# A change to a kernel

A Trainium2 kernel in raw Bass for eight cores. Each change is traced through the code before it is run; then its result is given, and at the end why.

## The inputs

From the reference program:

~~~python
D_MODEL = 1024
BATCH = 32
SEQ = 256
DEPTH = 4
DEC_BATCH = 2
DEC_SEQ = 2048
PAST_LEN = 256
GRID_W = 64
N_HEADS = 8
HEAD_DIM = 64
ATTN_WIDTH = N_HEADS * HEAD_DIM
CONV_WIDTH = D_MODEL // 2
CONV_K = 3
D_FF = 4 * D_MODEL
WIN_R = 8
WIN_C = 16
Q_BLOCK = 128
IN_COLS = 3 * ATTN_WIDTH + 3 * CONV_WIDTH + 2 * D_MODEL
SPLIT_POINTS = (ATTN_WIDTH, 2 * ATTN_WIDTH, 3 * ATTN_WIDTH,
                3 * ATTN_WIDTH + CONV_WIDTH, 3 * ATTN_WIDTH + 2 * CONV_WIDTH,
                3 * ATTN_WIDTH + 3 * CONV_WIDTH, 3 * ATTN_WIDTH + 3 * CONV_WIDTH + D_MODEL)
SCALE = HEAD_DIM ** -0.5
ALPHA = (2.0 * DEPTH) ** 0.25
BETA = (8.0 * DEPTH) ** -0.25
LN_EPS = 1e-5
def setup_inputs(seed: int = 0) -> dict:
    key = jax.random.key(seed)
    ks = jax.random.split(key, 32)
    n = jax.random.normal
    f32 = jnp.float32
    d = D_MODEL
    return {
        'x_prompt': n(ks[0], (BATCH, SEQ, d), f32),
        'x_sample': n(ks[1], (DEC_BATCH, DEC_SEQ, d), f32),
        'cache_k': n(ks[2], (DEC_BATCH, DEPTH, N_HEADS, PAST_LEN, HEAD_DIM), f32),
        'cache_v': n(ks[3], (DEC_BATCH, DEPTH, N_HEADS, PAST_LEN, HEAD_DIM), f32),
        'c': n(ks[4], (DEC_BATCH, d), f32),
        'c_ctx': n(ks[5], (d,), f32),
        'w_mod': n(ks[6], (DEPTH, d, 6 * d), f32) * (0.5 * d ** -0.5),
        'b_mod': n(ks[7], (DEPTH, 6 * d), f32) * 0.01,
        'w_in': n(ks[8], (DEPTH, d, IN_COLS), f32) * d ** -0.5,
        'rpb': n(ks[9], (DEPTH, N_HEADS, 2 * WIN_R - 1, 2 * WIN_C - 1), f32) * 0.5,
        'conv_w': n(ks[10], (DEPTH, CONV_K, CONV_WIDTH), f32) * CONV_K ** -0.5,
        'conv_b': n(ks[11], (DEPTH, CONV_WIDTH), f32) * 0.01,
        'w_attn_proj': n(ks[12], (DEPTH, ATTN_WIDTH, d), f32) * ATTN_WIDTH ** -0.5,
        'w_conv_proj': n(ks[13], (DEPTH, CONV_WIDTH, d), f32) * CONV_WIDTH ** -0.5,
        'w_o': n(ks[14], (DEPTH, d, d), f32) * (BETA * d ** -0.5),
        'ln1_g': 1.0 + 0.01 * n(ks[15], (DEPTH, d), f32),
        'ln1_b': 0.01 * n(ks[16], (DEPTH, d), f32),
        'w1': n(ks[17], (DEPTH, d, D_FF), f32) * d ** -0.5,
        'b1': 0.01 * n(ks[18], (DEPTH, D_FF), f32),
        'w2': n(ks[19], (DEPTH, D_FF, d), f32) * (BETA * D_FF ** -0.5),
        'b2': 0.01 * n(ks[20], (DEPTH, d), f32),
        'ln2_g': 1.0 + 0.01 * n(ks[21], (DEPTH, d), f32),
        'ln2_b': 0.01 * n(ks[22], (DEPTH, d), f32),
    }
~~~

## The kernel

This version passes the check below. Parts that the changes do not touch are left out, as marked.

~~~python
import numpy as np
from contextlib import ExitStack
import concourse.bass as bass
import concourse.mybir as mybir
from concourse.bass_utils import run_bass_kernel_spmd
F32 = mybir.dt.float32
BF16 = mybir.dt.bfloat16
AF = mybir.ActivationFunctionType
ALU = mybir.AluOpType
D = 1024
DEPTH = 4
H = 8
HD = 64
DFF = 4096
INC = 5120
SCALE = HD ** -0.5
ALPHA = (2.0 * DEPTH) ** 0.25
LN_EPS = 1e-5
EPS_P = LN_EPS / (ALPHA * ALPHA)
NEG = -30000.0
NCORES = 8
NKV = 2176
NFULL = 1984
NOUT = 1792
TS = (256, 768, 1280, 0, 1792)
TN = (512, 512, 512, 256, 192)
XOFF = (0, 4096, 8192, 12288, 14336)
ZW = 2032
EZ = 1806
TOP_ROWS = 18
JW = {0: (0, 2), 1: (0, 4), 2: (0, 6), 3: (0, 8), 4: (0, 8), 5: (2, 8), 6: (4, 8), 7: (6, 8)}
TO = {3: 0, 4: 8, 0: 16, 2: 18, 1: 24, 6: 28, 7: 32, 5: 34}
TO_EDGE = {4: 40, 5: 48}
NBLK = 56
QBLK = 14
UNITS = ("A0", "A1", "A2", "A3", "A4", "A5", "U0", "U1", "U2", "U3", "G0", "G1", "G2", "G3", "G4", "G5", "G6", "B0", "B1", "M0", "M1", "M2")
UNITS_OF = {"k": ("A0", "A1"), "v": ("A4", "A2"), "q": ("A3", "A5"), "u": ("A0", "A1"), "cg": ("A4", "A2"),
            "ga0": ("A0", "A1"), "bg": ("A4", "A2"), "ap0": ("A3",), "ga1": ("B0", "B1"), "ap1": ("A5",),
            "gc0": ("A0", "A1"), "cp0": ("A3",), "gc1": ("A4", "A2"), "cp1": ("A5",), "wo": ("U0", "U1", "U2", "U3")}
W1_UNITS = (("A0", "A1", "A4", "A2"), ("U2", "U3", "G0", "G1"))
MOD_UNITS = ("G6", "M0", "M1", "M2")
MOD_AT = 3
W2_UNITS = (("A3", "A5", "U0", "U1"), ("G2", "G3", "G4", "G5"))
NPB, NPT, NSC = 5, 6, 6
DVE_TILES = (2, 3)
SEMS = (("pe_out", "act_out", "dve_out", "pool_out", "const_in", "kv_x_in", "kctx_in", "vctx_in", "mask0", "mask1", "y_out")
        + tuple(f"x_in{t}" for t in range(5)) + tuple(f"spill{t}" for t in range(4))
        + tuple(f"stage{k}" for k in range(NSC)) + tuple("w_" + u for u in UNITS))
CO = {}
# ... lines 50 to 54 left out
NCONST = _at
class Counts:
    def __init__(self, sems, table):
        self.sems, self.table = sems, table
        self.reached, self.events = {}, {}
    def sig(self, sem, *names, by=1):
        self.reached[sem] = self.reached.get(sem, 0) + by
        for n in names:
            self.events[n] = (sem, self.reached[sem])
        return self.sems[sem], by
    def at(self, *name):
        if self.table is None:
            return self.sems["pe_out"], 1
        sem, value = self.table[name]
        return self.sems[sem], value
class Ring:
    def __init__(self, n):
        self.n, self.order, self.place = n, [], {}
    def take(self, *name):
        self.place[name] = len(self.order)
        self.order.append(name)
    def slot(self, *name):
        return self.place[name] % self.n
    def before(self, *name):
        k = self.place[name] - self.n
        return self.order[k] if k >= 0 else None
class Places:
    def __init__(self):
        self.last, self.had, self.where = {}, {}, {}
        self.turn = 0
    def take(self, places, *name):
        self.where[name] = tuple(places)
        self.had[name] = [self.last[p] for p in places if p in self.last]
        for p in places:
            self.last[p] = name
    def rotate(self, *name):
        self.take((self.turn % 7,), *name)
        self.turn += 1
def full_tiles(l):
    return (0, 1, 2, 3, 4) if l == 0 else (0, 1, 2, 3)
def kv_tiles(l):
    return ((0, 512), (1, 512), (2, 512), (3, 256)) + (((4, 384),) if l == 0 else ((4, 256),) if l == 1 else ())
def z_tiles(l):
    return ((0, 512), (1, 512), (2, 512), (3, 256)) + (((4, 224),) if l == 0 else ((4, 32),) if l == 1 else ())
# ... lines 99 to 132 left out
def beats(l):
# ... lines 134 to 148 left out
    for b in range(len(steps)):
        between.append(units[upto * len(units) // total:(upto + share[b]) * len(units) // total])
        upto += share[b]
    return steps, between
def mlp_items(l):
    return [(g, t) for g in range(4) for t in full_tiles(l)]
def mod_halves(l, k):
    j = k - MOD_AT
    return (j // 2, j % 2) if l + 1 < DEPTH and 0 <= j < 24 else None
def plan():
    bank, unit = Places(), Places()
    R = {"p": Ring(NPB), "pt": Ring(NPT), "sc": Ring(NSC)}
    for g in range(4):
# ... lines 162 to 164 left out
    def use(l, w):
        for kh, u in enumerate(UNITS_OF[w]):
            unit.take((u,), w, l, kh)
    def sums(l, which, t):
        bank.rotate("sum", l, which, t)
        bank.rotate("sq", l, which, t)
    def scratch(l, which, t):
        for n in ("mean", "rstd", "nmr"):
            R["sc"].take(n, l, which, t)
# ... lines 174 to 186 left out
    for l in range(DEPTH):
        tiles = full_tiles(l)
        last = tiles[-1]
# ... lines 190 to 244 left out
        for n, t in enumerate(tiles):
            for oc in range(8):
# ... lines 247 to 249 left out
                bank.rotate("wo", l, t, oc)
        def w1(g, t, norm=None):
            for fc in range(8):
                if norm is not None and fc == 4:
                    sums(l, 1, norm)
                    scratch(l, 1, norm)
                bank.rotate("w1", l, g, t, fc)
                R["pt"].take("w1", l, g, t, fc)
        items = mlp_items(l)
# ... lines 259 to 264 left out
            use(l + 1, "k")
            use(l + 1, "v")
            use(l + 1, "q")
        def mod_half(k):
            m = mod_halves(l, k)
            if m:
                unit.take((MOD_UNITS[(2 * m[0] + m[1]) % 4],), "mod", l + 1, *m)
                if m[1] == 0:
                    bank.take((7,), "mod", l + 1, m[0])
        w1(*items[0], last)
        for k, (g, t) in enumerate(items):
            if k + 1 < len(items):
                w1(*items[k + 1])
            mod_half(2 * k)
            for oc in range(8):
                if g == 3 and t != tiles[0] and oc == 4:
                    sums(l, 2, tiles[tiles.index(t) - 1])
                    scratch(l, 2, tiles[tiles.index(t) - 1])
                bank.rotate("w2", l, g, t, oc)
# ... lines 284 to 288 left out
def emit(table):
    nc = bass.Bass("TRN2", target_bir_lowering=False)
    def din(name, shape, dt=F32):
        return nc.dram_tensor(name, list(shape), dt, kind="ExternalInput").ap()
    def dout(name, shape):
        return nc.dram_tensor(name, list(shape), F32, kind="ExternalOutput").ap()
# ... lines 295 to 310 left out
    xs_d = [nc.dram_tensor(f"xs{t}", [128, 8 * TN[t]], F32).ap() for t in range(4)]
    es = ExitStack()
    def sb(name, shape, dt):
        return es.enter_context(nc.sbuf_tensor(name, list(shape), dt))
    X = sb("X", [128, 15872], F32)
    HM = sb("HM", [128, 8, NKV], BF16)
    GK = sb("GK", [128, 14336], BF16)
    ZB = sb("ZB", [128, 8192], BF16)
    QB = sb("QB", [128, 8192], BF16)
    RING = [sb(f"RG{i}", [128, 2048], BF16) for i in range(6)]
    SCR = sb("SCR", [128, NSC * 512], F32)
    PT = [sb(f"PT{i}", [128, 512], BF16) for i in range(NPT)]
    KCX = sb("KCX", [128, 4, 256], BF16)
    VCX = sb("VCX", [128, 1536], BF16)
    MODV = sb("MODV", [128, 2, 48, 2], F32)
    DER = sb("DER", [128, 7, 2, 8], F32)
    CST = sb("CST", [128, NCONST], F32)
    ONES = sb("ONES", [128, 128], BF16)
    SCB = sb("SCB", [128, 8, 2], BF16)
    EPSC = sb("EPSC", [128, 1], F32)
    PS = [es.enter_context(nc.psum_tensor(f"PS{i}", [128, 1024], F32)) for i in range(4)]
    sems = {n: es.enter_context(nc.semaphore("s_" + n)) for n in SEMS}
    XB = X[:, :].bitcast(BF16)
    SC = [SCR[:, 512 * i:512 * (i + 1)] for i in range(NSC)]
    MS = [X[:, 896 * i:896 * (i + 1)] for i in range(2)]
    EM = [XB[:, at_:at_ + 7168].rearrange("p (h f) -> p h f", h=2) for at_ in (3584, 24576)]
    V = XB[:, 10752:10752 + 13056].rearrange("p (c h f) -> p c h f", c=17, h=4)
    KT = GK[:, 0:8704].rearrange("p (h t) -> p h t", h=4)
    PB = [GK[:, 8704 + 1024 * i:8704 + 1024 * (i + 1)].rearrange("p (e n) -> p e n", e=2) for i in range(NPB)]
    GA = GK[:, :].rearrange("p (c t) -> p c t", c=8)
    GE = VCX[:, :].rearrange("p (c t) -> p c t", c=8)
    VCX4 = VCX[:, :].rearrange("p (c h f) -> p c h f", c=2, h=4)
    Z = ZB[:, 0:4 * ZW].rearrange("p (c w) -> p c w", c=4)
    HID = [ZB[:, 4096 * i:4096 * (i + 1)].rearrange("p (c n) -> p c n", c=8) for i in range(2)]
    QA = QB[:, 0:4 * NFULL].rearrange("p (h t) -> p h t", h=4)
    YS2 = QB[:, 0:4096].rearrange("p (c n) -> p c n", c=8)
    XK = QB[:, 0:3072].bitcast(F32).rearrange("p (c n) -> p c n", c=8)
    PLACE = {f"A{i}": RING[i][:, :] for i in range(6)}
# ... lines 349 to 352 left out
    C = Counts(sems, table)
    sig, at = C.sig, C.at
    bank, unit, R = plan()
    def ps(*name):
        b = bank.where[name][0]
        return PS[b // 2][:, (b % 2) * 512:(b % 2) * 512 + 512]
    def wunit(*name):
        return PLACE[unit.where[name][0]].rearrange("p (k n) -> p k n", k=4)
    def wsem(*name):
        return "w_" + unit.where[name][0]
# ... lines 363 to 370 left out
    WIN_COLS = {"q": 0, "k": 512, "v": 1024, "u": 1536, "bg": 2048, "cg": 2560, "ga0": 3072, "ga1": 3584, "gc0": 4096, "gc1": 4608}
    def vslot(chunk):
        return (chunk - 2) % 17
    def zview(cc, t, shift, n=None):
        if t == 4:
            return Z[:, cc, EZ + shift:EZ + shift + (n or 192)]
        if t == 3:
            return Z[:, cc, shift:shift + 256]
        b = 258 * (1 + 2 * t)
        return Z[:, cc, b:b + 516].rearrange("p (s w) -> p s w", w=258)[:, :, shift:shift + 256]
    def like_z(ap, t):
        return ap.rearrange("p (s w) -> p s w", w=256) if t < 3 else ap
    def tensor_program(e):
        def claim(*name):
            for freed in bank.had[name]:
                e.wait_ge(*at("psg_read", *freed))
        def group(name, n, halves, lhs, rhs, part=None, chunks=None):
            if not part:
                claim(*name)
            nk = 4 * len(halves)
            for kc in range(nk) if part is None else range(4 * part, 4 * part + 4):
                w = wunit(*halves[kc // 4])[:, kc % 4, :]
                if chunks:
                    e.wait_ge(*at(*chunks, kc))
                mm = e.matmul(ps(*name)[:, 0:n], lhsT=lhs(w, kc), rhs=rhs(w, kc), start=(kc == 0), stop=(kc == nk - 1))
            return mm
        def loaded(*halves):
            for w in halves:
                e.wait_ge(*at("w", *w))
        def mod_half_group(l, g, half):
            if half == 0:
                for kh in range(2):
                    e.wait_ge(*at("w", "mod", l, g, kh))
                claim("mod", l, g)
            for fl in (2 * half, 2 * half + 1):
                for kc in range(8):
                    mm = e.matmul(ps("mod", l, g)[:, 2 * fl:2 * fl + 2],
                                  lhsT=wunit("mod", l, g, kc // 4)[:, kc % 4, fl * 128:(fl + 1) * 128], rhs=SCB[:, kc, :],
                                  start=(kc == 0), stop=(kc == 7))
            if half:
                mm.then_inc(*sig("pe_out", ("w_read", "mod", l, g, 0), ("w_read", "mod", l, g, 1), ("psg", "mod", l, g)))
        def kv(l, t, n, last, norm):
            wk = [("k", l, 0), ("k", l, 1)]
            wv = [("v", l, 0), ("v", l, 1)]
# ... lines 415 to 418 left out
            for i in range(4):
                mm = group(("k", l, t, i), n, wk, lambda w, kc: w[:, i * 128:(i + 1) * 128], lambda w, kc: HM[:, kc, tok(t, n)],
                           chunks=("h", l, t) if t < 4 and i == 0 else None)
                mm.then_inc(*sig("pe_out", ("psg", "k", l, t, i), *([("w_read",) + w for w in wk] if last and i == 3 else [])))
            if norm is not None:
                ln_sums(l - 1, 2, norm)
            if t == 0:
                loaded(*wv)
            for i in range(n // 128):
                mm = group(("v", l, t, i), 512, wv, lambda w, kc: HM[:, kc, TS[t] + i * 128:TS[t] + (i + 1) * 128], lambda w, kc: w)
                mm.then_inc(*sig("pe_out", ("psg", "v", l, t, i),
                                 *([("w_read",) + w for w in wv] if last and i == n // 128 - 1 else [])))
        def q_group(l, hp, t, last):
            wq = [("q", l, 0), ("q", l, 1)]
            if hp == 0 and t == 0:
                loaded(*wq)
            mm = group(("q", l, hp, t), TN[t], wq, lambda w, kc: w[:, hp * 128:(hp + 1) * 128], lambda w, kc: HM[:, kc, tok(t)])
            mm.then_inc(*sig("pe_out", ("psg", "q", l, hp, t), *([("w_read",) + w for w in wq] if last else [])))
        def z_group(kind, l, cc, t, n, half, first, last):
            wz = [(kind, l, 0), (kind, l, 1)]
            if first:
                loaded(*wz)
            mm = group((kind, l, cc, t), n, wz, lambda w, kc: w[:, cc * 128:(cc + 1) * 128], lambda w, kc: HM[:, kc, tok(t, n)],
                       half)
            if half:
                mm.then_inc(*sig("pe_out", ("psg", kind, l, cc, t), *([("w_read",) + w for w in wz] if last else [])))
# ... lines 445 to 498 left out
        def gates(l):
            tiles = full_tiles(l)
            for rnd, (gn, pn) in enumerate((("ga", "ap"), ("gc", "cp"))):
                for half in range(2):
# ... lines 503 to 505 left out
                    for t in tiles:
                        n = TN[t]
                        end = t == tiles[-1]
                        for ol in range(4):
# ... lines 510 to 527 left out
                            mm = group((pn, l, t, oc), n, wp, lambda w, kc: w[:, ol * 128:(ol + 1) * 128],
                                       lambda w, kc: QA[:, kc, tok(t)] if rnd == 0 else zview(kc, t, 1))
                            mm.then_inc(*sig("pe_out", ("psg", pn, l, t, oc), *([("proj", l, rnd)] if end and oc == 7 else []),
                                             *([("w_read",) + w for w in wp] if end and ol == 3 else [])))
        def wo(l, t, last, norm):
            ww = [[("wo", l, ch * 2 + kh) for kh in range(2)] for ch in range(2)]
            if t == 0:
                loaded(*ww[0], *ww[1])
            e.wait_ge(*at("g1", l, t, 7))
            for oc in range(8):
                if norm is not None and oc == 4:
                    ln_sums(l, 1, norm)
                mm = group(("wo", l, t, oc), TN[t], ww[oc // 4], lambda w, kc: w[:, (oc % 4) * 128:(oc % 4) * 128 + 128],
                           lambda w, kc: g1v(t, kc))
                mm.then_inc(*sig("pe_out", ("psg", "wo", l, t, oc), *([("wo", l, t)] if oc == 7 else []),
                                 *([("w_read",) + w for w in ww[0] + ww[1]] if last and oc == 7 else [])))
        def ln_sums(l, which, t):
            n = TN[t]
            claim("sum", l, which, t)
            claim("sq", l, which, t)
            for c in range(8):
                e.wait_ge(*at("ys", l, which, t, c))
                ys = YS2[:, c, 0:n] if which == 2 else g1v(t, c)
                e.matmul(ps("sum", l, which, t)[:, 0:n], lhsT=ONES[:, :], rhs=HM[:, c, tok(t)], start=(c == 0), stop=(c == 7))
                mm = e.matmul(ps("sq", l, which, t)[:, 0:n], lhsT=ONES[:, :], rhs=ys, start=(c == 0), stop=(c == 7))
            mm.then_inc(*sig("pe_out", ("psg", "sum", l, which, t), ("psg", "sq", l, which, t)))
        def w1(l, g, t, last, norm=None):
            ww = [[("w1", l, g, ch * 2 + kh) for kh in range(2)] for ch in range(2)]
            if t == 0:
                loaded(*ww[0], *ww[1])
            for fc in range(8):
                if norm is not None and fc == 4:
                    ln_sums(l, 1, norm)
                mm = group(("w1", l, g, t, fc), TN[t], ww[fc // 4], lambda w, kc: w[:, (fc % 4) * 128:(fc % 4) * 128 + 128],
                           lambda w, kc: HM[:, kc, tok(t)], chunks=("h2", l, t) if g == 0 and fc == 0 else None)
                mm.then_inc(*sig("pe_out", ("psg", "w1", l, g, t, fc),
                                 *([("w_read",) + w for w in ww[0] + ww[1]] if last and fc == 7 else [])))
        def w2(l, g, t, k, last, norm):
            ww = [[("w2", l, g, ch * 2 + kh) for kh in range(2)] for ch in range(2)]
            if t == 0:
                loaded(*ww[0], *ww[1])
            e.wait_ge(*at("ff", l, g, t, 7))
            for oc in range(8):
                if norm is not None and oc == 4:
                    ln_sums(l, 2, norm)
                mm = group(("w2", l, g, t, oc), TN[t], ww[oc // 4], lambda w, kc: w[:, (oc % 4) * 128:(oc % 4) * 128 + 128],
                           lambda w, kc: HID[k % 2][:, kc, 0:TN[t]])
                mm.then_inc(*sig("pe_out", ("psg", "w2", l, g, t, oc), *([("ff_read", l, k)] if oc == 7 else []),
                                 *([("w_read",) + w for w in ww[0] + ww[1]] if last and oc == 7 else [])))
        def mod_half(l, k):
            m = mod_halves(l, k)
            if m:
                mod_half_group(l + 1, *m)
# ... lines 581 to 585 left out
        for l in range(DEPTH):
# ... lines 587 to 592 left out
                    q_group(l, hp, t, hp == 3 and t == tiles[-1])
            attention(l)
            gates(l)
            for n, t in enumerate(tiles):
                wo(l, t, n == len(tiles) - 1, tiles[n - 1] if n else None)
            items = mlp_items(l)
            w1(l, 0, tiles[0], False, tiles[-1])
            for k, (g, t) in enumerate(items):
                if k + 1 < len(items):
                    w1(l, *items[k + 1], items[k + 1][1] == tiles[-1])
                mod_half(l, 2 * k)
                w2(l, g, t, k, t == tiles[-1], tiles[tiles.index(t) - 1] if g == 3 and t != tiles[0] else None)
                mod_half(l, 2 * k + 1)
        ln_sums(DEPTH - 1, 2, full_tiles(DEPTH - 1)[-1])
    def scalar_program(e):
        def staged(name, n):
            freed = R["sc"].before(*name)
            if freed:
                if freed[0] in "kv":
                    e.wait_ge(*at("stg_out", *freed))
                else:
                    e.wait_ge(*at("sc_read", *freed))
            e.activation(out=sc(*name)[:, 0:n], in_=ps(*name)[:, 0:n], func=AF.Identity).then_inc(
                *sig("act_out", ("stg",) + name))
        def k_evict(l, t, i, n):
            name = ("k", l, t, i)
            e.wait_ge(*at("psg", *name))
            if t < 4:
                staged(name, n)
            e.activation(out=KT[:, i, tok(t, n)], in_=ps(*name)[:, 0:n], func=AF.Identity).then_inc(
                *sig("act_out", ("psg_read",) + name, ("k_in", l, "act")))
        def v_evict(l, t, i):
            name = ("v", l, t, i)
            e.wait_ge(*at("psg", *name))
            if t < 4:
                staged(name, 512)
            if (t, i) in ((0, 0), (1, 3)):
                x = 1 if t == 0 else 2
                e.wait_ge(*(at("spill", l - 1, x) if l else at("h", 0, x)))
            e.activation(out=V[:, vslot(TS[t] // 128 + i), :, :].rearrange("p h (s f) -> p h s f", s=3)[:, :, 0:3:2, :],
                         in_=ps(*name).rearrange("p (h s f) -> p h s f", h=4, s=2), func=AF.Identity).then_inc(
                *sig("act_out", ("psg_read",) + name, ("v_in", l, "act")))
        def load_em(l, hp, n):
            h, qt = n // 4, n % 4
            k = (l, hp * 2 + h, qt)
            e.wait_ge(*at("ms", *k))
            if n == 0 and hp <= 1:
                for x in ((0, 1), (3,))[hp]:
                    e.wait_ge(*(at("spill", l - 1, x) if l else at("h", 0, x)))
                if hp == 1 and l <= 1:
                    e.wait_ge(*at("h", l, 4))
            if n == 0 and hp >= 2:
                e.wait_ge(*at("em_read", l, hp - 2))
            e.activation(out=EM[hp % 2][:, h, qt * QBLK * 64:(qt + 1) * QBLK * 64], in_=MS[n % 2], func=AF.Exp).then_inc(
                *sig("act_out", ("ms_read",) + k, ("em", l, hp)))
# ... lines 648 to 710 left out
        def ybys(l, which, t, c):
            n = TN[t]
            e.wait_ge(*at("x_sum", l, which, t, c))
            if which == 1 and c == 0:
                e.wait_ge(*at("wo", l, t))
            if which == 2 and c == 0 and t != 0:
                ts = full_tiles(l)
                e.wait_ge(*at("psg", "sq", l, 2, ts[ts.index(t) - 1]))
            ys = YS2[:, c, 0:n] if which == 2 else g1v(t, c)
            e.activation(out=HM[:, c, tok(t)], in_=xt(t)[:, c, :], func=AF.Identity).then_inc(*sig("act_out"))
            e.activation(out=ys, in_=xt(t)[:, c, :], func=AF.Square).then_inc(*sig("act_out", ("ys", l, which, t, c)))
        def rstd(l, which, t):
            n = TN[t]
            buf = sc("rstd", l, which, t)
            e.wait_ge(*at("var", l, which, t))
            e.activation(out=buf[:, 0:n], in_=buf[:, 0:n], func=AF.Ln, bias=EPSC[:, 0:1], scale=1.0).then_inc(
                *sig("act_out", ("var_ln", l, which, t)))
            e.wait_ge(*at("var_ln", l, which, t))
            e.activation(out=buf[:, 0:n], in_=buf[:, 0:n], func=AF.Exp, scale=-0.5).then_inc(
                *sig("act_out", ("rstd", l, which, t)))
        def modulated(l, which, t, c):
            k, names = (3, ("h2", l, t)) if which == 1 else (0, ("h", l + 1, t))
            if which == 2 and l + 1 == DEPTH:
                return
            e.wait_ge(*at("x_norm", l, which, t, c))
            e.activation(out=HM[:, c, tok(t)], in_=xt(t)[:, c, :], func=AF.Identity, bias=der(k + 1, t, c),
                         scale=der(k, t, c)).then_inc(*sig("act_out", names + (c,), names))
        def square(l, k, fc):
            g, t = mlp_items(l)[k]
            if fc == 0 and k >= 2:
                e.wait_ge(*at("ff_read", l, k - 2))
            e.wait_ge(*at("relu", l, g, t, fc))
            e.activation(out=HID[k % 2][:, fc, 0:TN[t]], in_=pt("w1", l, g, t, fc)[:, 0:TN[t]], func=AF.Square).then_inc(
                *sig("act_out", ("ff", l, g, t, fc), ("pt_read", "w1", l, g, t, fc)))
        def mlp(l):
            tiles = full_tiles(l)
            nt = len(tiles)
            for n, t in enumerate(tiles):
                for c in range(8):
                    ybys(l, 1, t, c)
                    if n >= 2:
                        modulated(l, 1, tiles[n - 2], c)
                if n:
                    rstd(l, 1, tiles[n - 1])
            for c in range(8):
                square(l, 0, c)
                modulated(l, 1, tiles[nt - 2], c)
            rstd(l, 1, tiles[-1])
            for c in range(8):
                square(l, 1, c)
                modulated(l, 1, tiles[-1], c)
            items = mlp_items(l)
            for k, (g, t) in enumerate(items):
                n = tiles.index(t)
                end = k + 1 == len(items)
                if not end and k >= 1:
                    for c in range(8):
                        square(l, k + 1, c)
                        if g == 3 and n >= 2:
                            modulated(l, 2, tiles[n - 2], c)
                if g == 3:
                    for c in range(8):
                        ybys(l, 2, t, c)
                        if n >= 2 and end:
                            modulated(l, 2, tiles[n - 2], c)
                    if n:
                        rstd(l, 2, tiles[n - 1])
        def ln_tail(l):
            tiles = full_tiles(l)
            kvt = kv_tiles(l + 1) if l + 1 < DEPTH else ()
            for n in range(max(2, len(kvt))):
                if n == 1:
                    rstd(l, 2, tiles[-1])
                for c in range(10):
                    if c < 8 and n < len(kvt):
                        kv_evict(l + 1, n, c)
                    if c >= 2 and n < 2:
                        modulated(l, 2, tiles[len(tiles) - 2 + n], c - 2)
                if n < min(4, len(kvt)):
                    load_em(l + 1, 0, 2 * n)
                    load_em(l + 1, 0, 2 * n + 1)
        def kv_evict(l, n, c):
            kvt = kv_tiles(l)
            t, nk = kvt[n]
            if t in DVE_TILES:
                return
            if c < 4:
                k_evict(l, t, c, nk)
            elif c - 4 < nk // 128:
                v_evict(l, t, c - 4)
# ... lines 801 to 814 left out
    def vector_program(e):
        def mod_in(l, g):
            e.wait_ge(*at("psg", "mod", l, g))
            b0 = CO["bmod"] + l * 48 + g * 4
            e.tensor_tensor(out=MODV[:, l % 2, g * 4:g * 4 + 4, :], in0=ps("mod", l, g)[:, 0:8].rearrange("p (f k) -> p f k", k=2),
                            in1=CST[:, b0:b0 + 4].unsqueeze(2).to_broadcast([128, 4, 2]), op=ALU.add).then_inc(
                *sig("dve_out", ("modv", l, g), ("psg_read", "mod", l, g)))
        def modv(l, k):
            return MODV[:, l % 2, k * 8:(k + 1) * 8, :].rearrange("p c k -> p k c")
        def both(name, l):
            return CST[:, CO[name] + l * 8:CO[name] + (l + 1) * 8].unsqueeze(1).to_broadcast([128, 2, 8])
# ... lines 826 to 843 left out
        def derive_next(l):
            e.wait_ge(*at("modv", l, 3))
            e.tensor_scalar_add(out=DER[:, 0, :, :], in0=modv(l, 1), scalar1=1.0).then_inc(*sig("dve_out", ("sc1", l)))
            e.wait_ge(*at("sc1", l))
            if l == 0:
                e.tensor_scalar_add(out=DER[:, 1, :, :], in0=modv(l, 0), scalar1=0.0).then_inc(*sig("dve_out", ("der_h", l)))
            else:
                e.tensor_tensor(out=DER[:, 1, :, :], in0=DER[:, 0, :, :], in1=both("l2b", l - 1), op=ALU.mult).then_inc(
                    *sig("dve_out", ("b_sc1", l)))
                e.tensor_tensor(out=DER[:, 0, :, :], in0=DER[:, 0, :, :], in1=both("l2g", l - 1), op=ALU.mult).then_inc(
                    *sig("dve_out"))
                e.wait_ge(*at("b_sc1", l))
                e.tensor_tensor(out=DER[:, 1, :, :], in0=DER[:, 1, :, :], in1=modv(l, 0), op=ALU.add).then_inc(
                    *sig("dve_out", ("der_h", l)))
            e.wait_ge(*at("der_h", l))
# ... lines 859 to 923 left out
        def kv_evict(l):
            for t in DVE_TILES:
                n = TN[t]
                if l and t == 2:
                    e.wait_ge(*at("spill", l - 1, t))
                for w, i in [("k", i) for i in range(4)] + [("v", i) for i in range(n // 128)]:
                    name = (w, l, t, i)
                    cols = n if w == "k" else 512
                    freed = R["sc"].before(*name)
                    if freed:
                        e.wait_ge(*at(*(("stg_out",) if freed[0] in "kv" else ("sc_read",)), *freed))
                    e.wait_ge(*at("psg", *name))
                    e.tensor_copy(out=sc(*name)[:, 0:cols], in_=ps(*name)[:, 0:cols]).then_inc(*sig("dve_out", ("stg",) + name))
                    if w == "k":
                        e.tensor_copy(out=KT[:, i, tok(t)], in_=ps(*name)[:, 0:n]).then_inc(
                            *sig("dve_out", ("psg_read",) + name, ("k_in", l, "dve")))
                    else:
                        e.tensor_copy(out=V[:, vslot(TS[t] // 128 + i), :, :].rearrange("p h (s f) -> p h s f", s=3)[:, :, 0:3:2, :],
                                      in_=ps(*name).rearrange("p (h s f) -> p h s f", h=4, s=2)).then_inc(
                            *sig("dve_out", ("psg_read",) + name, ("v_in", l, "dve")))
# ... lines 944 to 958 left out
        def gates(l):
# ... lines 960 to 977 left out
            for half in range(2):
                for t in tiles:
                    n = TN[t]
                    for ol in range(4):
# ... lines 982 to 992 left out
                        e.tensor_tensor(out=g1v(t, oc), in0=g1v(t, oc), in1=tmp[:, 0:n], op=ALU.add).then_inc(
                            *sig("dve_out", ("g1", l, t, oc), ("pt_read", "gconv", l, t, oc)))
        def residual(l, which, name, t, oc, kind, after=None):
            if after:
                e.wait_ge(*at(*after))
            e.wait_ge(*at("psg", *name))
            e.scalar_tensor_tensor(out=xt(t)[:, oc, :], in0=ps(*name)[:, 0:TN[t]], scalar=der(kind, t, oc), in1=xt(t)[:, oc, :],
                                   op0=ALU.mult, op1=ALU.add).then_inc(
                *sig("dve_out", ("x_sum", l, which, t, oc), ("psg_read",) + name, ("x_acc",) + name))
        def ln_chain(l, which, t):
            n = TN[t]
            mean, var, sq = (sc(x, l, which, t)[:, 0:n] for x in ("mean", "rstd", "nmr"))
            for x in ("mean", "rstd", "nmr"):
                freed = R["sc"].before(x, l, which, t)
                if freed and freed[0] in "kv":
                    e.wait_ge(*at("stg_out", *freed))
            e.wait_ge(*at("psg", "sum", l, which, t))
            e.tensor_scalar_mul(out=mean, in0=ps("sum", l, which, t)[:, 0:n], scalar1=1.0 / D).then_inc(
                *sig("dve_out", ("mean", l, which, t), ("psg_read", "sum", l, which, t)))
            e.wait_ge(*at("mean", l, which, t))
            e.tensor_tensor(out=sq, in0=mean, in1=mean, op=ALU.mult).then_inc(*sig("dve_out", ("mean_sq", l, which, t)))
            e.wait_ge(*at("mean_sq", l, which, t))
            e.scalar_tensor_tensor(out=var, in0=ps("sq", l, which, t)[:, 0:n], scalar=1.0 / D, in1=sq, op0=ALU.mult,
                                   op1=ALU.subtract).then_inc(
                *sig("dve_out", ("var", l, which, t), ("psg_read", "sq", l, which, t)))
        def ln_shift(l, which, t):
            n = TN[t]
            mean, rs, nmr = (sc(x, l, which, t)[:, 0:n] for x in ("mean", "rstd", "nmr"))
            e.wait_ge(*at("rstd", l, which, t))
            e.scalar_tensor_tensor(out=nmr, in0=mean, scalar=-1.0, in1=rs, op0=ALU.mult, op1=ALU.mult).then_inc(
                *sig("dve_out", ("nmr", l, which, t), ("sc_read", "mean", l, which, t)))
        def ln_apply(l, which, t, c):
            n = TN[t]
            x = xt(t)[:, c, :]
            if c == 0:
                ln_shift(l, which, t)
            e.tensor_tensor(out=x, in0=x, in1=sc("rstd", l, which, t)[:, 0:n], op=ALU.mult).then_inc(
                *sig("dve_out", ("x_rstd", l, which, t, c), ("sc_read", "rstd", l, which, t)))
            e.wait_ge(*at("x_rstd", l, which, t, c))
            e.tensor_tensor(out=x, in0=x, in1=sc("nmr", l, which, t)[:, 0:n], op=ALU.add).then_inc(
                *sig("dve_out", ("x_norm", l, which, t, c), ("sc_read", "nmr", l, which, t)))
        def relu(l, g, t, fc):
            freed = R["pt"].before("w1", l, g, t, fc)
            if freed:
                e.wait_ge(*at("pt_read", *freed))
            e.wait_ge(*at("psg", "w1", l, g, t, fc))
            e.tensor_scalar(out=pt("w1", l, g, t, fc)[:, 0:TN[t]], in0=ps("w1", l, g, t, fc)[:, 0:TN[t]],
                            scalar1=cst("b1", l * 32 + g * 8 + fc), scalar2=0.0, op0=ALU.add, op1=ALU.max).then_inc(
                *sig("dve_out", ("relu", l, g, t, fc), ("psg_read", "w1", l, g, t, fc)))
        def mod_turn(l, k):
            m = mod_halves(l, k)
            if m and m[1]:
                mod_in(l + 1, m[0])
        def mlp(l):
            tiles = full_tiles(l)
            nt = len(tiles)
            items = mlp_items(l)
            for n, t in enumerate(tiles):
                e.wait_ge(*at("x_back", l, t))
                for c in range(8):
                    residual(l, 1, ("wo", l, t, c), t, c, 2)
                    if n >= 2:
                        ln_apply(l, 1, tiles[n - 2], c)
                    if n and c == 5:
                        ln_chain(l, 1, tiles[n - 1])
            for c in range(8):
                relu(l, *items[0], c)
                ln_apply(l, 1, tiles[nt - 2], c)
                if c == 5:
                    ln_chain(l, 1, tiles[-1])
            for c in range(8):
                relu(l, *items[1], c)
                ln_apply(l, 1, tiles[-1], c)
            for k, (g, t) in enumerate(items):
                n = tiles.index(t)
                if k + 1 < len(items) and k >= 1:
                    for c in range(8):
                        relu(l, *items[k + 1], c)
                        if g == 3 and n >= 2:
                            ln_apply(l, 2, tiles[n - 2], c)
                for oc in range(8):
                    after = ("x_next", l, 1, t, oc) if g == 0 else ("x_acc", "w2", l, g - 1, t, oc)
                    residual(l, 2, ("w2", l, g, t, oc), t, oc, 5, after)
                    if oc == 3:
                        mod_turn(l, 2 * k)
                    if g == 3 and n >= 2 and k + 1 == len(items):
                        ln_apply(l, 2, tiles[n - 2], oc)
                    if g == 3 and n and oc == 5:
                        ln_chain(l, 2, tiles[n - 1])
                if g == 3 and n == 0 and l + 1 < DEPTH:
                    derive_next(l + 1)
            for c in range(8):
                ln_apply(l, 2, tiles[nt - 2], c)
            ln_chain(l, 2, tiles[-1])
            for c in range(8):
                ln_apply(l, 2, tiles[-1], c)
        e.memset(ONES[:, :], 1.0).then_inc(*sig("dve_out"))
        e.memset(EPSC[:, :], EPS_P).then_inc(*sig("dve_out", ("ones",)))
# ... lines 1091 to 1110 left out
    def gpsimd_program(e):
        def load(wd, l, r0, c0, *name):
            for freed in unit.had[name]:
                e.wait_ge(*at("w_read", *freed))
            e.dma_start(out=wunit(*name), in_=wd[l, r0:r0 + 512, c0:c0 + 512].rearrange("(k p) n -> p k n", p=128)).then_inc(
                *sig(wsem(*name), ("w",) + name, by=16))
        def load_in(l, w):
            for kh in range(2):
                load(win_d, l, kh * 512, WIN_COLS[w], w, l, kh)
        def load_ctx(l):
            e.dma_start(out=KCX[:, :, :], in_=kctx_d[l]).then_inc(*sig("kctx_in", ("kctx", l), by=16))
            e.dma_start(out=VCX[:, :].rearrange("p (c n) -> p c n", c=2), in_=vctx_d[l]).then_inc(
                *sig("vctx_in", ("vctx", l), by=16))
        def affine(l, which, t):
            if which == 2 and t == 4:
                return
            for c in range(8):
                if which == 1:
                    g, b, after = cst("l1g", l * 8 + c), der(6, t, c), ("h2", l, t, c)
                else:
                    g, b = cst("l2g", l * 8 + c), cst("l2b", l * 8 + c)
                    after = ("h", l + 1, t, c) if l + 1 < DEPTH else ("x_norm", l, 2, t, c)
                e.wait_ge(*at(*after))
                e.tensor_scalar(out=xt(t)[:, c, :], in0=xt(t)[:, c, :], scalar1=g, scalar2=b, op0=ALU.mult, op1=ALU.add).then_inc(
                    *sig("pool_out", ("x_next", l, which, t, c)))
        def load_mod(l, g, kh):
            load(wmod_d, l, kh * 512, g * 512, "mod", l, g, kh)
        def mod_half(l, k):
            m = mod_halves(l, k)
            if m:
                load_mod(l + 1, *m)
# ... lines 1142 to 1150 left out
        for l in range(DEPTH):
# ... lines 1152 to 1173 left out
            def load_w1(g):
                for ch in range(2):
                    for kh in range(2):
                        load(w1_d, l, kh * 512, g * 1024 + ch * 512, "w1", l, g, ch * 2 + kh)
            def load_w2(g):
                for ch in range(2):
                    for kh in range(2):
                        load(w2_d, l, g * 1024 + kh * 512, ch * 512, "w2", l, g, ch * 2 + kh)
            load_w1(0)
            nt = len(tiles)
            for t in tiles[:nt - 2]:
                affine(l, 1, t)
            load_w2(0)
            affine(l, 1, tiles[nt - 2])
            e.wait_ge(*at("psg", "sq", l, 1, tiles[-1]))
            load_w1(1)
            load_w2(1)
            if l + 1 < DEPTH:
                load_ctx(l + 1)
            affine(l, 1, tiles[-1])
            for k in range(-3, 2 * len(items)):
                if k == 2 * nt - 3:
                    load_w1(2)
                if k == 2 * nt - 1:
                    load_w2(2)
                if k == 4 * nt - 3:
                    load_w1(3)
                if k == 4 * nt - 1:
                    load_w2(3)
                mod_half(l, k + 4)
            if l + 1 < DEPTH:
                for w in ("k", "v", "q"):
                    load_in(l + 1, w)
            for t in tiles:
                affine(l, 2, t)
    def sync_program(e):
        def kv_out(l, t):
            for w in "kv":
                for i in range(4 if w == "k" else TN[t] // 128):
                    k = R["sc"].slot(w, l, t, i)
                    e.wait_ge(*at("stg", w, l, t, i))
                    if w == "k":
                        e.dma_start(out=kT_o[l, i * 128:(i + 1) * 128, tok(t)], in_=SC[k][:, 0:TN[t]]).then_inc(
                            *sig(f"stage{k}", ("stg_out", w, l, t, i), by=16))
                    else:
                        e.dma_start(out=v_o[l, TS[t] + i * 128:TS[t] + (i + 1) * 128, :], in_=SC[k][:, :]).then_inc(
                            *sig(f"stage{k}", ("stg_out", w, l, t, i), by=16))
        def spill(l, t):
            e.wait_ge(*at("x_next", l, 2, t, 7))
            e.dma_start(out=xs_d[t][:, :], in_=X[:, XOFF[t]:XOFF[t] + 8 * TN[t]]).then_inc(
                *sig(f"spill{t}", ("spill", l, t), by=16))
        def tables(l, hp, first, count):
            for n in range(first, first + count):
                k = (l, hp * 2 + n // 4, n % 4)
                if hp == 0 and n == 0:
                    e.wait_ge(*(at("spill", l - 1, 0) if l else at("h", 0, 0)))
                if hp or n >= 2:
                    m = hp * 8 + n - 2
                    e.wait_ge(*at("ms_read", l, m // 4, m % 4))
                e.dma_start(out=MS[n % 2], in_=mtab_d[l, k[1], :, k[2] * QBLK * 64:(k[2] + 1) * QBLK * 64]).then_inc(
                    *sig(f"mask{n % 2}", ("ms",) + k, by=16))
        def back(l, t):
            src = x_d[t] if l == 0 or t == 4 else xs_d[t]
            if l:
                e.wait_ge(*at("spill", l - 1, t))
            e.dma_start(out=X[:, XOFF[t]:XOFF[t] + 8 * TN[t]], in_=src[:, :]).then_inc(
                *sig(f"x_in{t}", ("x_back", l, t), by=16))
# ... lines 1241 to 1272 left out
        for k in range(NSC):
            last = [n for n in R["sc"].order if R["sc"].slot(*n) == k and n[0] in "kv"][-1]
            e.wait_ge(*at("stg_out", *last))
    with nc.Block() as block:
        @block.tensor
        def _(e):
            tensor_program(e)
        @block.scalar
        def _(e):
            scalar_program(e)
        @block.vector
        def _(e):
            vector_program(e)
        @block.gpsimd
        def _(e):
            gpsimd_program(e)
        @block.sync
        def _(e):
            sync_program(e)
    es.close()
    return nc, C.events
def build_program():
    _, table = emit(None)
    return emit(table)[0]
def _pc(v, nchunk):
    Ld = v.shape[0]
    return np.ascontiguousarray(v.reshape(Ld, nchunk, 128).transpose(2, 0, 1).reshape(128, Ld * nchunk))
def _tiled(x):
    n = x.shape[0]
    return np.ascontiguousarray(x.reshape(n, 8, 128).transpose(2, 1, 0).reshape(128, 8 * n))
# ... lines 1303 to 1312 left out
    for c, (j0, j1), at, base in places:
# ... lines 1314 to 1332 left out
_NC_CACHE = {}
_HOOK = {}
def kernel(x_prompt, x_sample, cache_k, cache_v, c, c_ctx, w_mod, b_mod, w_in, rpb, conv_w, conv_b,
# ... lines 1336 to 1343 left out
    for core in range(NCORES):
# ... lines 1345 to 1387 left out
    R = res.results
    def tokens(core):
        y = np.empty((NOUT, D), np.float32)
        for t in range(4):
            y[TS[t]:TS[t] + TN[t]] = R[core][f"y{t}"].reshape(128, 8, TN[t]).transpose(2, 1, 0).reshape(TN[t], D)
        return y
# ... lines 1394 to 1398 left out
    for core in range(NCORES):
# ... lines 1400 to 1412 left out
~~~

## The check

Each version is built for the chip and then run in the instruction-level simulator with its race detector on. The run must end, and the outputs must be finite and agree with the reference within bounds. A version can fail by a data race, a semaphore race, a deadlock, NaN or inf, wrong values, a read of memory that it has not written, or a refusal by the build. The simulator fills memory that was never written with NaN and refuses most reads of bytes that still belong to an earlier tile.

## Change 1, to the kernel above

~~~diff
--- before.py
+++ after.py
@@ -38,8 +38,8 @@
             "ga0": ("A0", "A1"), "bg": ("A4", "A2"), "ap0": ("A3",), "ga1": ("B0", "B1"), "ap1": ("A5",),
             "gc0": ("A0", "A1"), "cp0": ("A3",), "gc1": ("A4", "A2"), "cp1": ("A5",), "wo": ("U0", "U1", "U2", "U3")}
 W1_UNITS = (("A0", "A1", "A4", "A2"), ("U2", "U3", "G0", "G1"))
-MOD_UNITS = ("G6", "M0", "M1", "M2")
-MOD_AT = 3
+MOD_UNITS = {1: ("M1", "M2", "G6", "M0"), 2: ("M0", "M1", "G6", "M2"), 3: ("M1", "M2", "G6", "M0")}
+MOD_AT = 4
 W2_UNITS = (("A3", "A5", "U0", "U1"), ("G2", "G3", "G4", "G5"))
 NPB, NPT, NSC = 5, 6, 6
 DVE_TILES = (2, 3)
@@ -152,6 +152,20 @@
     return steps, between
 def mlp_items(l):
     return [(g, t) for g in range(4) for t in full_tiles(l)]
+def norm_blocks(nt):
+    blocks = [("wo", n) for n in range(2, nt)] + [("w1", 0), ("w1", 1)]
+    for k in range(nt - 1):
+        blocks += [("w2", k), ("w1", k + 2)]
+    halves = [(j, 4 * h) for j in range(nt) for h in range(2)]
+    out = {blocks[0]: halves[0:2]}
+    for b, h in zip(blocks[1:], halves[2:]):
+        out[b] = [h]
+    return out
+def norm_chunks(nt, block, c):
+    halves = norm_blocks(nt).get(block, [])
+    if len(halves) == 2:
+        return [(halves[c // 4][0], halves[c // 4][1] + c % 4)]
+    return [(j, c0 + c) for j, c0 in halves if c < 4]
 def mod_halves(l, k):
     j = k - MOD_AT
     return (j // 2, j % 2) if l + 1 < DEPTH and 0 <= j < 24 else None
@@ -268,13 +282,13 @@
         def mod_half(k):
             m = mod_halves(l, k)
             if m:
-                unit.take((MOD_UNITS[(2 * m[0] + m[1]) % 4],), "mod", l + 1, *m)
+                unit.take((MOD_UNITS[l + 1][(2 * m[0] + m[1]) % 4],), "mod", l + 1, *m)
                 if m[1] == 0:
                     bank.take((7,), "mod", l + 1, m[0])
-        w1(*items[0], last)
+        w1(*items[0], last if len(tiles) == 4 else None)
         for k, (g, t) in enumerate(items):
             if k + 1 < len(items):
-                w1(*items[k + 1])
+                w1(*items[k + 1], last if len(tiles) == 5 and k == 0 else None)
             mod_half(2 * k)
             for oc in range(8):
                 if g == 3 and t != tiles[0] and oc == 4:
@@ -596,10 +610,10 @@
             for n, t in enumerate(tiles):
                 wo(l, t, n == len(tiles) - 1, tiles[n - 1] if n else None)
             items = mlp_items(l)
-            w1(l, 0, tiles[0], False, tiles[-1])
+            w1(l, 0, tiles[0], False, tiles[-1] if len(tiles) == 4 else None)
             for k, (g, t) in enumerate(items):
                 if k + 1 < len(items):
-                    w1(l, *items[k + 1], items[k + 1][1] == tiles[-1])
+                    w1(l, *items[k + 1], items[k + 1][1] == tiles[-1], tiles[-1] if len(tiles) == 5 and k == 0 else None)
                 mod_half(l, 2 * k)
                 w2(l, g, t, k, t == tiles[-1], tiles[tiles.index(t) - 1] if g == 3 and t != tiles[0] else None)
                 mod_half(l, 2 * k + 1)
@@ -745,34 +759,38 @@
         def mlp(l):
             tiles = full_tiles(l)
             nt = len(tiles)
+            items = mlp_items(l)
+            def norm_beside(block, c):
+                for j, chunk in norm_chunks(nt, block, c):
+                    modulated(l, 1, tiles[j], chunk)
             for n, t in enumerate(tiles):
                 for c in range(8):
                     ybys(l, 1, t, c)
-                    if n >= 2:
-                        modulated(l, 1, tiles[n - 2], c)
+                    norm_beside(("wo", n), c)
                 if n:
                     rstd(l, 1, tiles[n - 1])
-            for c in range(8):
-                square(l, 0, c)
-                modulated(l, 1, tiles[nt - 2], c)
-            rstd(l, 1, tiles[-1])
-            for c in range(8):
-                square(l, 1, c)
-                modulated(l, 1, tiles[-1], c)
-            items = mlp_items(l)
+            for n in range(2):
+                for c in range(8):
+                    square(l, n, c)
+                    norm_beside(("w1", n), c)
+                if n == nt - 4:
+                    rstd(l, 1, tiles[-1])
             for k, (g, t) in enumerate(items):
                 n = tiles.index(t)
                 end = k + 1 == len(items)
                 if not end and k >= 1:
                     for c in range(8):
                         square(l, k + 1, c)
-                        if g == 3 and n >= 2:
+                        norm_beside(("w1", k + 1), c)
+                        if g == 3 and n >= 2 and c < 4:
                             modulated(l, 2, tiles[n - 2], c)
+                for c in range(8):
+                    norm_beside(("w2", k), c)
                 if g == 3:
                     for c in range(8):
                         ybys(l, 2, t, c)
-                        if n >= 2 and end:
-                            modulated(l, 2, tiles[n - 2], c)
+                        if n >= 2 and c < 4:
+                            modulated(l, 2, tiles[n - 2], c if end else 4 + c)
                     if n:
                         rstd(l, 2, tiles[n - 1])
         def ln_tail(l):
@@ -781,11 +799,13 @@
             for n in range(max(2, len(kvt))):
                 if n == 1:
                     rstd(l, 2, tiles[-1])
-                for c in range(10):
+                for c in range(12):
+                    if n == 0 and c < 4:
+                        modulated(l, 2, tiles[-3], 4 + c)
                     if c < 8 and n < len(kvt):
                         kv_evict(l + 1, n, c)
-                    if c >= 2 and n < 2:
-                        modulated(l, 2, tiles[len(tiles) - 2 + n], c - 2)
+                    if c >= 4 and n < 2:
+                        modulated(l, 2, tiles[len(tiles) - 2 + n], c - 4)
                 if n < min(4, len(kvt)):
                     load_em(l + 1, 0, 2 * n)
                     load_em(l + 1, 0, 2 * n + 1)
@@ -1047,40 +1067,45 @@
             tiles = full_tiles(l)
             nt = len(tiles)
             items = mlp_items(l)
+            def norm_beside(block, c):
+                for j, chunk in norm_chunks(nt, block, c):
+                    ln_apply(l, 1, tiles[j], chunk)
             for n, t in enumerate(tiles):
                 e.wait_ge(*at("x_back", l, t))
                 for c in range(8):
                     residual(l, 1, ("wo", l, t, c), t, c, 2)
-                    if n >= 2:
-                        ln_apply(l, 1, tiles[n - 2], c)
+                    norm_beside(("wo", n), c)
                     if n and c == 5:
                         ln_chain(l, 1, tiles[n - 1])
-            for c in range(8):
-                relu(l, *items[0], c)
-                ln_apply(l, 1, tiles[nt - 2], c)
-                if c == 5:
-                    ln_chain(l, 1, tiles[-1])
-            for c in range(8):
-                relu(l, *items[1], c)
-                ln_apply(l, 1, tiles[-1], c)
+            for n in range(2):
+                for c in range(8):
+                    relu(l, *items[n], c)
+                    norm_beside(("w1", n), c)
+                    if n == nt - 4 and c == 5:
+                        ln_chain(l, 1, tiles[-1])
             for k, (g, t) in enumerate(items):
                 n = tiles.index(t)
-                if k + 1 < len(items) and k >= 1:
+                end = k + 1 == len(items)
+                if not end and k >= 1:
                     for c in range(8):
                         relu(l, *items[k + 1], c)
-                        if g == 3 and n >= 2:
+                        norm_beside(("w1", k + 1), c)
+                        if c == 3:
+                            mod_turn(l, 2 * k - 1)
+                        if g == 3 and n >= 2 and c < 4:
                             ln_apply(l, 2, tiles[n - 2], c)
                 for oc in range(8):
                     after = ("x_next", l, 1, t, oc) if g == 0 else ("x_acc", "w2", l, g - 1, t, oc)
                     residual(l, 2, ("w2", l, g, t, oc), t, oc, 5, after)
-                    if oc == 3:
-                        mod_turn(l, 2 * k)
-                    if g == 3 and n >= 2 and k + 1 == len(items):
-                        ln_apply(l, 2, tiles[n - 2], oc)
+                    norm_beside(("w2", k), oc)
+                    if g == 3 and n >= 2 and oc < 4:
+                        ln_apply(l, 2, tiles[n - 2], oc if end else 4 + oc)
                     if g == 3 and n and oc == 5:
                         ln_chain(l, 2, tiles[n - 1])
                 if g == 3 and n == 0 and l + 1 < DEPTH:
                     derive_next(l + 1)
+            for c in range(4, 8):
+                ln_apply(l, 2, tiles[nt - 3], c)
             for c in range(8):
                 ln_apply(l, 2, tiles[nt - 2], c)
             ln_chain(l, 2, tiles[-1])
@@ -1181,17 +1206,21 @@
                         load(w2_d, l, g * 1024 + kh * 512, ch * 512, "w2", l, g, ch * 2 + kh)
             load_w1(0)
             nt = len(tiles)
-            for t in tiles[:nt - 2]:
-                affine(l, 1, t)
+            affine(l, 1, tiles[0])
             load_w2(0)
-            affine(l, 1, tiles[nt - 2])
+            affine(l, 1, tiles[1])
             e.wait_ge(*at("psg", "sq", l, 1, tiles[-1]))
             load_w1(1)
             load_w2(1)
             if l + 1 < DEPTH:
                 load_ctx(l + 1)
+            for t in tiles[2:-1]:
+                affine(l, 1, t)
+            e.wait_ge(*at("h2", l, tiles[-1], 7))
+            for k in range(-4, 0):
+                mod_half(l, k + 5)
             affine(l, 1, tiles[-1])
-            for k in range(-3, 2 * len(items)):
+            for k in range(2 * len(items)):
                 if k == 2 * nt - 3:
                     load_w1(2)
                 if k == 2 * nt - 1:
@@ -1200,7 +1229,7 @@
                     load_w1(3)
                 if k == 4 * nt - 1:
                     load_w2(3)
-                mod_half(l, k + 4)
+                mod_half(l, k + 5)
             if l + 1 < DEPTH:
                 for w in ("k", "v", "q"):
                     load_in(l + 1, w)
~~~

### Trace

1. The diff, in order.
 - `MOD_UNITS` becomes a dict keyed by layer 1..3, and `MOD_AT` goes from 3 to 4.
 - `norm_blocks` and `norm_chunks` are new and schedule LN1 in half tiles.
 - `plan`: the unit for mod halves comes from the dict, and `sums`/`scratch` for the last LN1 tile move to the second w1 item when nt = 5.
 - Tensor: the matching move of `ln_sums`.
 - Scalar: `mlp` and `ln_tail` follow half-tile order.
 - Vector: the same order, and `mod_turn(l, 2*k-1)` moves into the relu loop.
 - GpSimd: affines are reordered, there is a new wait on `("h2", l, tiles[-1], 7)`, and mod loads run at `k+5`.

2. LN1 blocks, nt = 4. By hand: wo2 takes t0 whole, wo3 takes t1 first half, w1:0 t1 second half, w1:1 and w2:0 take t2, w1:2 and w2:1 take t3. Is h2 ready in time? PE needs t2 for item 2 in iteration 1, after w2(0). It needs t3 for item 3 in iteration 2, after w2(1). `ln_chain(last)` runs in w1:0 at c = 5, after t1's last apply at c = 3, and the scalar `rstd` follows that block. The t3 applies start in w1:2, so the order holds.

3. LN1 blocks, nt = 5. t1 fills wo3 and wo4, t2 fills w1:0 and w1:1, t3 fills w2:0 and w1:2, t4 fills w2:1 and w1:3. The last chain sits in w1:1 at c = 5 and reuses t2's three slots, last read at c = 3 there. The `mean` wait inside `ln_chain` covers earlier vector work before the other two slots are written. PE places that sum in w1 of item 1, as `plan` does.

4. Can GpSimd deadlock? The `h2 last 7` wait needs w2(1)'s residuals (nt = 4), which need `x_next` of tile 1; `affine(l, 1, tiles[1])` is issued earlier. At nt = 5 it needs relu of item 3, and PE issues w1 of item 3 before `mod_half(l, 4)` in iteration 2. `load_w2(0)` precedes w2's needs. Mod load j waits for the reads of j−4: j = 4 waits for group 0, read at PE index 5, which needs only loads 0 and 1. `load_w1(2)` at k = 5 follows load j = 5, far ahead of item 8. No cycle among the printed lines.

5. `mod_turn`. PE finishes group g at index 2g+5, after w2(g+2). The vector call in block k has j = 2k−5, so group k−3, for k = 3..14. All 12 groups are taken, and k = 14 is not the end for 16 items. `derive_next` at k = 12 needs group 3, taken at k = 6. This closes.

6. LN2 halves. For n = 2, tile 0 gets chunks 0..3 beside relu and 4..7 beside w2. At the end, tile nt−3 gets 0..3, then `for c in range(4, 8)`. Scalar takes 4..7 in `ln_tail` through `modulated(l, 2, tiles[-3], 4 + c)`. Each chunk appears once on both engines, and `x_norm` orders them.

7. Where do the M units live? The `PLACE` lines are left out. Units hold 2048 bf16; M0..M2 need 6144, exactly SCR's 3072 F32. RING is the A units, GK is exactly seven G units, ZB holds HID, and HM, X and PT are live in the MLP. QB holds four units, matching U0..U3. So SCR is the fitting home, with Mi over scratch slots 2i and 2i+1. The new wait on `h2 last 7` before the first mod load fits this too: it is where LN1 stops using SC.

8. Do the last mod reads now meet LN2's scratch? Before: j = 22, 23 had indices 25 and 26, so the last read preceded w2(13) on PE. Now j = 23 has index 27, and `mod_half(l, 2 * k + 1)` for k = 13 comes after w2(13). At nt = 4, k = 13 is g = 3, n = 1, and the vector runs `ln_chain(l, 2, tiles[0])` at oc = 5. That chain waits on `("psg", "sum", l, 2, t)`, issued by PE at oc = 4 of w2(13), before the final mod half. So its three slots are written with nothing ordering them after that read. Safety rests entirely on the unit of j = 23, position 3: M2 for l = 1, M0 for l = 2.

9. Slots from the ring. Printed stagings per layer: k 16, v 4+4+4+2 = 14, so 30. LN1 and LN2 take 3 per tile. Layer 0: 30 + 15 + 15 = 60. At l = 1, LN1 starts at 90 and LN2 tile 0 at 102, slots 0, 1, 2; M2 is slots 4, 5, disjoint. A layer with four tiles adds 30 + 24 = 54, again a multiple of 6. At l = 2, LN2 tile 0 is at 156, slots 0, 1, 2; M0 is slots 0, 1, an overlap.

10. Could hidden takes shift this? A uniform extra e per layer moves l = 1 by 2e and l = 2 by 3e. The l = 1 entry is disjoint only for e = 0 or 3 mod 6, and only 3 would rescue l = 2. `ln_chain` waits only for names in "kv" and names no other user of the ring, so e = 0 is the natural reading, but the left-out lines of `plan` do not prove it. At l = 0, tile 0's LN2 chain is at k = 16, long after index 27, so key 1 is harmless.

11. Does another wait order the overlap at l = 2? `ln_chain` waits for `stg_out` only if the freed name is kv; here the freed owners are LN1 names. `("w_read", "mod", 3, 11, 1)` is signalled by the final matmul, and no vector line before that chain waits for it. `mod_turn` for group 11 comes at k = 14, later. Nor does PE wait for the chain. So the vector writes mean and variance into M0 while PE may still have to read w_mod there. The Trainium skill's overview says engines run independently, and unsynchronised access to the same memory is a hazard.

12. Weighing. LN1, LN2, affines and loads close. The remaining fault is at l = 2, item 13: a DVE write of SC slots 0 and 1 against a PE read of M0, unordered either way. Values would suffer too, but the detector should meet the race first. Doubt stays over the unseen `PLACE` and ring lines. The forecast is a data race.

Verdict before the run: it fails with a data race (chance of passing: 27 in 100).

### Result

The version passed the check. It also gave the right result on a Trainium2 chip.

## Why change 1 passed

A near version failed with a data race:

~~~text
RaceCondition: Single-core race (core 0)
READ(SCR) without proper synchronization with prior op WRITE(SCR) which is Activation instruction #419, but this READ is only synchronized with Activation instructions through #411.
Prior Instruction I-27037 : ACT Activation out=[dt.float32@SCR_set+2560:[[3072, 128], [1, 192]]] in=[dt.float32@SCR_set+2560:[[3072, 128], [1, 192]], dt.float32@EPSC_set:[[1, 128], [1, 1]], 1, 0] func=ActivationFunctionType.Ln  update:S[s_act_out]++1
[cut]
~~~

From that version to this one (the hunks that bear on the fault; one other is left out):

~~~diff
--- before.py
+++ after.py
@@ -283,11 +283,11 @@
             m = mod_halves(l, k)
             if m:
-                unit.take((MOD_UNITS[(2 * m[0] + m[1]) % 4],), "mod", l + 1, *m)
+                unit.take((MOD_UNITS[l + 1][(2 * m[0] + m[1]) % 4],), "mod", l + 1, *m)
                 if m[1] == 0:
                     bank.take((7,), "mod", l + 1, m[0])
-        w1(*items[0], last)
+        w1(*items[0], last if len(tiles) == 4 else None)
         for k, (g, t) in enumerate(items):
             if k + 1 < len(items):
-                w1(*items[k + 1])
+                w1(*items[k + 1], last if len(tiles) == 5 and k == 0 else None)
             mod_half(2 * k)
             for oc in range(8):
@@ -611,8 +611,8 @@
                 wo(l, t, n == len(tiles) - 1, tiles[n - 1] if n else None)
             items = mlp_items(l)
-            w1(l, 0, tiles[0], False, tiles[-1])
+            w1(l, 0, tiles[0], False, tiles[-1] if len(tiles) == 4 else None)
             for k, (g, t) in enumerate(items):
                 if k + 1 < len(items):
-                    w1(l, *items[k + 1], items[k + 1][1] == tiles[-1])
+                    w1(l, *items[k + 1], items[k + 1][1] == tiles[-1], tiles[-1] if len(tiles) == 5 and k == 0 else None)
                 mod_half(l, 2 * k)
                 w2(l, g, t, k, t == tiles[-1], tiles[tiles.index(t) - 1] if g == 3 and t != tiles[0] else None)
@@ -770,11 +770,10 @@
                 if n:
                     rstd(l, 1, tiles[n - 1])
-            for c in range(8):
-                square(l, 0, c)
-                norm_beside(("w1", 0), c)
-            rstd(l, 1, tiles[-1])
-            for c in range(8):
-                square(l, 1, c)
-                norm_beside(("w1", 1), c)
+            for n in range(2):
+                for c in range(8):
+                    square(l, n, c)
+                    norm_beside(("w1", n), c)
+                if n == nt - 4:
+                    rstd(l, 1, tiles[-1])
             for k, (g, t) in enumerate(items):
                 n = tiles.index(t)
@@ -1079,12 +1078,10 @@
                     if n and c == 5:
                         ln_chain(l, 1, tiles[n - 1])
-            for c in range(8):
-                relu(l, *items[0], c)
-                norm_beside(("w1", 0), c)
-                if c == 5:
-                    ln_chain(l, 1, tiles[-1])
-            for c in range(8):
-                relu(l, *items[1], c)
-                norm_beside(("w1", 1), c)
+            for n in range(2):
+                for c in range(8):
+                    relu(l, *items[n], c)
+                    norm_beside(("w1", n), c)
+                    if n == nt - 4 and c == 5:
+                        ln_chain(l, 1, tiles[-1])
             for k, (g, t) in enumerate(items):
                 n = tiles.index(t)
~~~

The closest risk is scratch reuse in layer 0, which has five tiles. `NSC` is 6 and each LayerNorm takes three slots, so LN1 tiles 2 and 4 share theirs. `norm_blocks(5)` puts tile 2's chunks 0 to 3 beside `("w1", 0)` and 4 to 7 beside `("w1", 1)`. The chain for tile 4 must come after that second half. `if n == nt - 4 and c == 5:` places it at n = 1, c = 5, after the last tile 2 apply at c = 3; the scalar `rstd`, the PE sums and the plan's takes move likewise.

The near version ran `ln_chain(l, 1, tiles[-1])` inside w1 item 0, before tile 2's second half. Its message names a `Ln` of 192 columns, the width of tile 4, at SCR+2560, which is slot 5. The reader is cut, but its count places it. Counting back from `Ln` #419 through the near version's scalar order, #411 is `square(l, 0, 2)`. With `NPT` = 6 that is the `pt_read` which the vector's first `relu` of item 1 awaits. The next vector read of SCR is `ln_apply` of tile 2, chunk 4, reading `rstd`.

The deciding rule comes from the code: a ring slot may be rewritten only after its earlier owner's last read. The message shows the breach.

The `MOD_UNITS` edit bears on a separate risk, the last mod read beside LN2 scratch. The pass shows no race there; its exact slots are not fully printed.

The trace in hindsight. Steps 9 to 11 went wrong. Step 8 holds on the printed lines: nothing orders that chain after the last mod read, so safety rests on the slots. Step 11 rightly found no other wait, but took the overlap from step 9 as given. Step 9 counted "30 + 15 + 15 = 60" as if all ring takes were printed, and step 10 tried only "A uniform extra e per layer". Layer 0 has five tiles and the others four, as `full_tiles` shows, so equal extras had no ground. With `MOD_UNITS` keyed by layer, the printed code also pointed to phases that differ between layers.

The message later refuted e = 0: that count puts tile 4's LN1 `rstd` at place 43, slot 1, not 5. Layer 0 therefore has an extra of 4 modulo 6 before that take. Extras of 4, 2, 2 would start LN2 tile 0 at slot 0 for l = 1 and slot 2 for l = 2, clear of M2 and M0 under step 7's layout; these values are an example.

Step 12's overlap in l = 2 is thus unproved, and the pass reported none. Step 3 was right and closed the near version's actual fault.

To carry over. When a normalisation is split into halves over later blocks, check that the chain of the tile sharing its ring slots is issued after the last half's reads, for each tile count. Do not forecast an overlap from a ring phase that assumes equal takes in layers of different tile counts.
